# A change to a kernel

A Trainium2 kernel in raw Bass. Each change is traced through the code before it is run; then its result is given, and at the end why.

## The inputs

From the reference program:

~~~python
D_MODEL = 1024
BATCH = 1
SEQ = 1024
DEPTH = 1
N_MEM = 256
D_MIX = D_MODEL
RET_WIDTH = D_MIX // 2
RET_HEADS = 4
RET_HEAD_DIM = RET_WIDTH // RET_HEADS
POOL_WIDTH = D_MIX - RET_WIDTH
POOL_WINDOWS = (2, 4, 8, 16)
POOL_GROUP = POOL_WIDTH // len(POOL_WINDOWS)
IN_COLS = 4 * RET_WIDTH + POOL_WIDTH
CHUNK = 128
ROPE_BASE = 10000.0
XA_HEADS = 4
XA_HEAD_DIM = D_MODEL // XA_HEADS
D_FF = ((8 * D_MODEL // 3 + 255) // 256) * 256
CONV_WIDTH = 3
EPS = 1e-6
DEPTH_2 = 2
N_A_LAYERS = DEPTH_2 // 2
N_B_LAYERS = DEPTH_2 - N_A_LAYERS
HEAD_DIM = 128
GDN_HEADS = D_MODEL // HEAD_DIM
GDN_DK = HEAD_DIM
GDN_DV = HEAD_DIM
GDN_WIDTH = GDN_HEADS * HEAD_DIM
CONV_K = 4
CHUNK_2 = 64
FOX_HEADS = D_MODEL // HEAD_DIM
FOX_WIDTH = FOX_HEADS * HEAD_DIM
Q_BLOCK = 128
_drawn_inputs = setup_inputs
def setup_inputs(seed=0):
    out = dict(first_inputs(seed))
    for name, value in second_inputs(seed + 1).items():
        if name != "x":
            out[name + "_2"] = value
    return out
def setup_inputs(seed=0):
    import zlib
    import numpy as np
    out = dict(_drawn_inputs(seed))
    spreads = {}
    factors = {'ret_gn_g': 5.262,
     'xa_norm_g': 8.0,
     'mem_norm_g': 8.0,
     'ffn_norm_g': 3.037,
     'ffn_conv_b': 6.038,
     'kv_k_norm_2': 3.038,
     'fox_q_norm_2': 4.098}
    for name, (base, spread) in spreads.items():
        noise = np.random.default_rng([zlib.crc32(name.encode()), seed]).standard_normal(out[name].shape)
        drawn = base * np.exp(spread * noise) if base else spread * noise
        out[name] = __import__('jax').numpy.asarray(drawn.astype(out[name].dtype))
    for name, factor in factors.items():
        out[name] = (out[name] * factor).astype(out[name].dtype)
    return out
~~~

## The kernel

This version passes the check below. Parts that the changes do not touch are left out, as marked.

~~~python
import math
from contextlib import ExitStack
import numpy as np
import concourse.bass as bass
from concourse import mybir
F32 = mybir.dt.float32
F32R = mybir.dt.float32r
I32 = mybir.dt.int32
ALU = mybir.AluOpType
ACT = mybir.ActivationFunctionType
AX_X = mybir.AxisListType.X
P = 128
S = 1024
D = 1024
KT = D // P
HALF = 512
NB = S // P
EPS = 1e-6
N_MEM = 256
RET_HEADS, RET_DH = 4, 128
# ... lines 21 to 24 left out
PAIRS = D_FF // P
FF_STEPS = PAIRS // 2
# ... lines 27 to 30 left out
BLK = 16
# ... lines 32 to 41 left out
T_GDN = T_FF + 2 * PAIRS + 2 * FF_STEPS
# ... lines 43 to 45 left out
FO_A = 3
# ... lines 47 to 69 left out
FO_TURN, FO_SLABS, FO_GROUPS = half_plan(FO_A)
# ... lines 71 to 89 left out
VEC_AT, _n = {}, 0
for _name, _width in VEC_NAMES:
    VEC_AT[_name] = _n
    _n += _width
VEC_COLS = _n
# ... lines 95 to 123 left out
def build(nc, w_stream, x_t, mem_t, positions, vecs, rows, small_w, pool_w, consts, x_spill, c_rows, out):
    ctx = ExitStack()
    with ctx:
        def sb(name, shape, dt=F32):
            return ctx.enter_context(nc.sbuf_tensor(name, shape, dt))
        def sem(name):
            return ctx.enter_context(nc.semaphore(name))
# ... lines 131 to 133 left out
        const = sb("const", [P, CONST_COLS])
        vec = sb("vec", [P, VEC_COLS])
        row = sb("row", [P, N_SMALL])
        poolw = sb("poolw", [P, 4, P])
        small_raw = sb("small_raw", [P, KT, N_SMALL])
        small_hi = sb("small_hi", [P, KT, N_SMALL], F32R)
        small_lo = sb("small_lo", [P, KT, N_SMALL], F32R)
        tiny = sb("tiny", [P, 16, 64])
        stat = sb("stat", [P, 32])
        by_head = sb("gdn_cols", [P, 2, 7, NB])
        rn = sb("rstd_cols", [P, 8 * NB])
        state = sb("state", [P, P])
        rhs_r = sb("rhs_r", [P, P])
# ... lines 147 to 152 stand in the diff
        H = sb("head", [P, 4, S])
        N = sb("norm", [P, 4, S])
        with nc.sbuf_tensor("yt", [P, KT, S], F32) as yt:
            pass
        with nc.sbuf_tensor("memx", [P, KT, N_MEM], F32) as memx, \
                nc.sbuf_tensor("mem_hi", [P, KT, N_MEM], F32R) as mem_hi, \
                nc.sbuf_tensor("mem_lo", [P, KT, N_MEM], F32R) as mem_lo, \
# ... lines 160 to 166 left out
        X = xres[:, :, :].rearrange("p k s -> p (k s)")
# ... lines 168 to 170 left out
        GP0, GP1 = X[:, 0:S + 3], X[:, S + 3:2 * (S + 3)]
        G0 = 2 * (S + 3)
        AT, MT, TI, TT, V_RAW = [X[:, G0 + i * S:G0 + (i + 1) * S] for i in range(5)]
# ... lines 174 to 176 left out
        SQ, SQ_PAD = BLK * BLK, BLK * (BLK + 1)
        blocks = const[0:N_BLK, CONST_AT["dmat"]:CONST_AT["dmat"] + 2 * SQ_PAD + HALF]
        B_MT, B_TT, B_PROD = blocks[:, 0:SQ_PAD], blocks[:, SQ_PAD:2 * SQ_PAD], blocks[:, 2 * SQ_PAD:]
# ... lines 180 to 191 left out
        R_FIN, R_TMP = rn[:, 5 * NB:6 * NB], rn[:, 6 * NB:7 * NB]
# ... lines 193 to 197 left out
        POOL_U, POOL_B = [X[:, 5 * S + i * W_POOL:5 * S + (i + 1) * W_POOL] for i in range(2)]
        POOL_C, POOLED = Nf[:, 0:W_POOL], Nf[:, W_POOL:W_POOL + S]
        FP = S + 2
        gp = [ctx.enter_context(nc.psum_tensor(f"gemm{i}", [P, S], F32)) for i in range(2)]
        ps = [ctx.enter_context(nc.psum_tensor(f"small{i}", [P, S], F32)) for i in range(2)]
        pa, pb = ps[0][:, :], ps[1][:, :]
# ... lines 204 to 206 left out
        def vc(name, i):
            return vec[:, VEC_AT[name] + i:VEC_AT[name] + i + 1]
        def chunks(ap):
            return ap.rearrange("p (n c) -> p n c", c=P)
        def ck(ap, n):
            return ap[:, n * P:(n + 1) * P]
        def over(ap, n):
            return ap.rearrange("p (a c) -> p a c", a=1).broadcast_to([P, n, P])
        ident, ones, triu = cn("ident"), cn("ones"), cn("triu")
# ... lines 216 to 219 left out
        spilled, stored = sem("spilled"), sem("stored")
# ... lines 221 to 224 left out
        tile_out, tile_added = sem("tile_out"), sem("tile_added")
        sq_ready, sq_added = sem("sq_ready"), sem("sq_added")
        norm_mm, norm_root, norm_scaled = sem("norm_mm"), sem("norm_root"), sem("norm_scaled")
        norm_rstd, norm_wide, wide_out = sem("norm_rstd"), sem("norm_wide"), sem("wide_out")
        post_scaled, fin_scaled = sem("post_scaled"), sem("fin_scaled")
# ... lines 230 to 239 left out
        pads_zero, pool_in, pool_mm, pool_y = sem("pads_zero"), sem("pool_in"), sem("pool_mm"), sem("pool_y")
# ... lines 241 to 245 left out
        down_mm, down_ev = sem("down_mm"), sem("down_ev")
        gates_mm, gates_out, gates_e, gates_ready = sem("gates_mm"), sem("gates_out"), sem("gates_e"), sem("gates_ready")
# ... lines 248 to 251 left out
        zeroed, planes_zero = sem("zeroed"), sem("planes_zero")
# ... lines 253 to 272 left out
        RET, GDN, FOX = RET_HEADS, GDN_HEADS, FOX_HEADS
        NMIX, NMEM, NXA, NFF, NFIN, NGDN, NGP, NFOX, NFP = range(9)
# ... lines 275 to 278 left out
        F_MM, F_OUT, F_E, F_READY = 2, 2, 2, 1
        C_MM, C_MOVED = 2, 16 * NB
# ... lines 281 to 286 stand in the diff
            return N_GROUPS * min(max(s - GO_FROM, 0), GO_TO - GO_FROM) // (GO_TO - GO_FROM) if w == GDN else 0
        RISE = {1: 10, 2: 6, 3: 3}
# ... lines 289 to 299 left out
        def fo_units(lo, hi):
            return [(m, c, f) for _, m, k, c, f in FO_GROUPS[lo:hi]
# ... lines 302 to 312 stand in the diff
        def gdn_dst(h, j):
            return (H[:, h % 2, :], yt[:, h, :], V_RAW)[j]
        GDN_TILE = (1, 0, 2, 3)
# ... lines 316 to 319 left out
        def _(sp):
            sp.dma_start(raw[0][:, :, :], w_stream[0]).then_inc(w_loaded[0], 16)
            for k in range(KT):
                if k == 1:
                    sp.dma_start(raw[1][:, :, :], w_stream[1]).then_inc(w_loaded[1], 16)
                sp.dma_start(xres[:, k, :], x_t[k]).then_inc(x_loaded[k], 16)
# ... lines 326 to 333 left out
            for n in range(T_FOX - T_GDN):
                t, src = T_GDN + n, T_GDN + n
                if t < T_GO:
                    src = T_GDN + n // 4 * 4 + GDN_TILE[n % 4]
                sp.wait_ge(w_split, t - 1)
                sp.dma_start(raw[t % 2][:, :, :], w_stream[src]).then_inc(w_loaded[t % 2], 16)
                if n == 3:
# ... lines 341 to 347 stand in the diff
                if n % 4 == 3 and 0 < n // 4 < GDN:
                    h = n // 4
                    sp.wait_ge(inv_x_mm, len(LEVELS) * h)
                    sp.dma_start(TI, g_row(h)).then_inc(rows_in, 16)
                h = (n - 5) // 4
                if n % 4 == 1 and 0 <= h < GDN:
# ... lines 354 to 359 left out
                    sp.dma_start(B_MT[:, 0:SQ].rearrange("p (r c) -> p r c", c=BLK), diagonal(mt_plane)).then_inc(diag_in, 16)
                if n % 4 == 2 and 0 <= h < GDN:
                    sp.wait_ge(diag_inv, h + 1)
                    sp.dma_start(diagonal(t_plane), B_T.rearrange("p (r c) -> p r c", c=BLK)).then_inc(t_out, 16)
                    sp.dma_start(diagonal(tt_plane), B_TT[:, 0:SQ].rearrange("p (r c) -> p r c", c=BLK)).then_inc(tt_out, 16)
                    sp.wait_ge(gd_attn, h + 1)
                    sp.wait_ge(t_out, 16 * (h + 1))
                    sp.dma_start(chunks(TI), whole(t_plane)).then_inc(ti_in, 16)
# ... lines 368 to 388 left out
        def _(pool):
# ... lines 390 to 410 left out
            gain = vec[:, VEC_AT["kv_g"]:VEC_AT["kv_g"] + KT].rearrange("p (k a) -> p k a", a=1)
# ... lines 412 to 432 left out
            def fox_slot(i, j):
                t, s, name = T_FOX + j, j % 2, ("kv_g", "fox_g", "kv_g", "fox_g")[j]
                gain = vec[:, VEC_AT[name]:VEC_AT[name] + KT].rearrange("p (k a) -> p k a", a=1)
# ... lines 436 to 464 left out
        def _(pe):
            mm = nc.tensor.matmul
# ... lines 467 to 540 left out
            def half_groups(lo, hi):
                for i in range(lo, hi):
                    slab, m, k, c, f = FO_GROUPS[i]
                    d, e, at = slab // KT % 2, slab % KT, half(c)
                    fresh_tile = e == 0 and (i == 0 or FO_GROUPS[i - 1][0] != slab)
                    first = k == 0 or (f is not None and m < FO_A)
# ... lines 547 to 549 left out
                    if f is None:
                        b = m % 2
                        if first and c == 0 and m >= 2:
                            pe.wait_ge(tile_out, EV_FO + m - 1)
                    else:
# ... lines 555 to 563 stand in the diff
                    if fresh_tile and slab:
                        head.then_inc(pe_slot, 1)
                    mm(gp[b][:, at], whi[d][:, e, :], hlo[:, k, at], start=False, stop=False)
                    last = mm(gp[b][:, at], wlo[d][:, e, :], hhi[:, k, at], start=False, stop=done)
                    if i == len(FO_GROUPS) - 1:
                        last.then_inc(pe_slot, 1)
# ... lines 570 to 576 stand in the diff
                last.then_inc(norm_mm, 1)
            def half_spread(c):
                pe.wait_ge(norm_rstd, S_FP + 1 + c)
                for n in range(4 * c, 4 * c + 4):
                    last = nc.tensor.transpose(ck(pa, n), R_TMP[:, n:n + 1].broadcast_to([P, P]), ident)
                last.then_inc(norm_wide, 1)
            def token_sums(dst, src):
                for n in range(NB):
                    last = mm(dst[:, n:n + 1], ck(src, n), ones[:, 0:1], start=True, stop=True)
                return last
            def spread(dst, cols):
                for n in range(NB):
                    last = nc.tensor.transpose(ck(dst, n), cols[:, n:n + 1].broadcast_to([P, P]), ident)
                return last
            def norm_sum(j, width=S):
                pe.wait_ge(sq_added, KT * (j + 1))
                src = N[:, 2, :] if j != NMEM else H[:, 1, 0:N_MEM]
# ... lines 594 to 596 left out
                last.then_inc(norm_mm, 1)
# ... lines 598 to 783 left out
            pe.wait_ge(tile_added, 2 * KT)
            def ff_start(s):
                if s == 25:
                    pe.wait_ge(sq_added, KT * (NFF + 1))
                    token_sums(pa[:, 0:NB], N[:, 2, :]).then_inc(norm_mm, 1)
# ... lines 789 to 800 left out
            with pe.Fori(1, FF_STEPS // 2) as r:
                for b in range(2):
# ... lines 803 to 809 stand in the diff
                    for c in range(0, S, HALF):
                        last = dot3(pa[0:c1 - c0, c:c + HALF], small_hi[:, k, c0:c1], small_lo[:, k, c0:c1],
                                    hhi[:, k, c:c + HALF], hlo[:, k, c:c + HALF], k == 0, k == KT - 1)
                last.then_inc(done, 1)
            def narrow_turn(w, src, done):
                for n in range(NB):
# ... lines 816 to 839 stand in the diff
            def even(ap, b):
                return ap.rearrange("p (a two b) -> p a two b", two=2, b=b)[:, :, 0, :]
            def gdn_chunk(g, n, step):
                u, k = NB * g + n, H[:, g % 2, :]
                if step == 0 and n:
                    pe.wait_ge(ch_s, u)
                    mm(pa[:, 0:P], ck(k, n), state[:, :], start=True, stop=True).then_inc(ch_ks, 1)
                if step == 1:
                    pe.wait_ge(ch_r, u + 1)
                    mm(pa[:, HALF:HALF + P], ck(TT, n), rhs_r[:, :], start=True, stop=True).then_inc(ch_vn_mm, 1)
                    if n:
                        mm(ck(pb, n), state[:, :], ck(N[:, 1, :], n), start=True, stop=False)
                if step == 2:
                    pe.wait_ge(ch_vn, u + 1)
                    mm(ck(pb, n), v_new[:, :], ck(AT, n), start=(n == 0), stop=True)
                    mm(pa[:, P:2 * P], ck(N[:, 2, :], n), v_new[:, :], start=True, stop=True).then_inc(ch_s_mm, 1)
# ... lines 856 to 981 left out
            pe.wait_ge(sq_added, KT * (NGP + 1))
            token_sums(pa[:, 0:NB], N[:, 2, :]).then_inc(norm_mm, 1)
            pe.wait_ge(norm_rstd, S_GP + 1)
            spread(pa, R_TMP).then_inc(norm_wide, 1)
            def fox_start(s):
                if s == 31:
                    narrow(N_AB, N_SMALL, gates_mm)
                if s == 33:
# ... lines 990 to 996 stand in the diff
                    pe.wait_ge(gates_out, F_OUT + 2)
                    spread(pb, R_H).then_inc(norm_wide, 1)
                if s == 44:
                    pe.wait_ge(wide_out, 4)
                    pe.wait_ge(gates_ready, F_READY + 1)
                    mm(pb[:, 0:64], triu, tiny[:, 11, :], start=True, stop=True)
                    mm(pb[:, 64:128], ones, tiny[:, 11, :], start=True, stop=True).then_inc(cum_mm, 1)
# ... lines 1004 to 1094 left out
        def _(act):
            A = nc.scalar.activation
            steps = [0]
            def done(ins):
                steps[0] += 1
                ins.then_inc(act_step, 1)
            def settle():
                act.wait_ge(act_step, steps[0])
            def square(j, k, src):
                n = KT * j + k
                if n >= 2:
                    act.wait_ge(sq_added, n - 1)
                A(squares(j, k), src, ACT.Square).then_inc(sq_ready, 1)
            def root(j, width=S):
                act.wait_ge(norm_mm, j + 1)
                dst = N[:, 3, :] if j != NMEM else H[:, 1, N_MEM:2 * N_MEM]
                A(dst, pa[:, 0:width], ACT.Sqrt, bias=eps[:, 0:1], scale=1.0 / D).then_inc(norm_root, 1)
            def hi_parts(p, srcs, dst, waits=None, free=None):
                for k in range(KT):
# ... lines 1114 to 1117 left out
                    A(dst[:, k, :], srcs(k), ACT.Copy).then_inc(h_hi_done, 1)
            def evac(t, ev, dst, b, func=ACT.Copy, width=S):
                act.wait_ge(pe_slot, t + 1)
                A(dst, gp[b][:, 0:width], func).then_inc(tile_out, 1)
            def part_out(order, lo, hi, n):
                for m in parts_done(order, lo, hi):
                    act.wait_ge(share_mm, (PART + KT - 1) * n + m + 1)
                    A(yt[:, m, :], gp[m % 2][:, :], ACT.Copy).then_inc(tile_out, 1)
            def shares_out(ev, n, norm):
                for f, m in enumerate(FINAL):
                    if f < 2:
                        act.wait_ge(share_mm, (PART + KT - 1) * n + PART + f + 1)
                        A(yt[:, m, :], gp[m % 2][:, :], ACT.Copy).then_inc(tile_out, 1)
                        act.wait_ge(tile_out, ev + PART + f + 1)
                    else:
# ... lines 1133 to 1141 stand in the diff
                        act.wait_ge(share_mm, FO_MM + m + 1)
                        A(yt[:, m, :], gp[m % 2][:, :], ACT.Copy).then_inc(tile_out, 1)
                        continue
                    if m < FO_A:
                        act.wait_ge(share_added, FO_ADDED + FO_A * c + m + 1)
                    else:
                        if (c, f) == (1, KT - 1):
                            act.wait_ge(pe_slot, T_END)
                        else:
                            act.wait_ge(share_mm, FO_MM + FO_A + KT * c + f + 1)
                        A(yt[:, m, half(c)], gp[(FO_A + f) % 2][:, half(c)], ACT.Copy).then_inc(tile_out, 1)
                        act.wait_ge(tile_out, EV_FO + FO_A + (KT - FO_A) * c + m - FO_A + 1)
                    half_square(m, c, f)
            def half_root(c):
                act.wait_ge(norm_mm, NFP + 1 + c)
                A(R_TMP[:, 4 * c:4 * c + 4], pa[:, c * HALF:c * HALF + 4], ACT.Sqrt, bias=eps[:, 0:1],
                  scale=1.0 / D).then_inc(norm_root, 1)
# ... lines 1159 to 1170 left out
            def ret_tile(h, j):
                t = T_RET + 4 * h + j
                if j < 2:
                    dst = (yt[:, h, :], H[:, h % 2, :])[j]
# ... lines 1175 to 1255 left out
            for i, (kind, m) in enumerate(MIX_OUT):
# ... lines 1257 to 1259 left out
                else:
# ... lines 1261 to 1264 left out
                    dst = Nf[:, m * N_MEM:(m + 1) * N_MEM] if m < KT else \
# ... lines 1266 to 1272 left out
            for w in range(XA_HEADS + 1):
                g, h = w - 1, w
                for s in range(33):
# ... lines 1276 to 1291 left out
                    if s % 16 == 2:
# ... lines 1293 to 1295 left out
                        for q in range(4):
                            last = A(H[:, 2, q * N_MEM:(q + 1) * N_MEM], pa[:, q * N_MEM:(q + 1) * N_MEM], ACT.Exp,
                                     bias=stat[:, 4 + q:5 + q], scale=R_H2[:, 4 * f + q:4 * f + q + 1], accum_out=stat[:, 8 + q:9 + q])
# ... lines 1299 to 1321 left out
            A(R_H, pa[:, 0:NB], ACT.Sqrt, bias=eps[:, 0:1], scale=1.0 / D).then_inc(norm_root, 1)
# ... lines 1323 to 1334 left out
            with act.Fori(1, FF_STEPS // 2) as r:
                for b in range(2):
                    up(2 * r + b, b)
            up(FF_STEPS - 1, 0)
            act.wait_ge(fin_scaled, 1)
            for k in range(KT):
                act.wait_ge(down_ev, 8 * (FF_STEPS - 1) + k + 1)
                if k == 0:
# ... lines 1343 to 1356 stand in the diff
            A(WIDE_GDN, pb, ACT.Copy).then_inc(wide_out, 1)
            def gdn_gates():
# ... lines 1359 to 1363 left out
                done(A(tiny[:, 3, :], tiny[:, 3, :], ACT.Exp, scale=-1.0))
                done(A(tiny[:, 6, :], tiny[:, 6, :], ACT.Exp, scale=-1.0))
                done(A(row[:, 0:GDN], row[:, 0:GDN], ACT.Exp))
                settle()
                A(tiny[:, 3, :], tiny[:, 3, :], ACT.Ln, bias=1.0).then_inc(gates_e, 1)
# ... lines 1369 to 1383 left out
            def gdn_tile(h, j):
# ... lines 1385 to 1395 left out
                A(gdn_dst(h, j), (GP0, GP1)[n % 2][:, 3:3 + S], ACT.Copy,
                  scale=vc("gdn_w", (3 * 3 + GDN_TILE[j]) * GDN + h)).then_inc(gd_tap3, 1)
# ... lines 1398 to 1437 left out
            def gdn_back(g, w, s):
# ... lines 1439 to 1460 left out
                if s >= at and (s - at) % 3 == 1 and (s - at) // 3 < NB:
# ... lines 1462 to 1466 left out
                    A(v_new[:, :], pa[:, HALF:HALF + P], ACT.Copy, scale=by_head[:, g % 2, BETA_RK, n:n + 1]).then_inc(ch_vn, 1)
# ... lines 1468 to 1471 left out
                if s == at + 2:
                    act.wait_ge(gd_o, g + 1)
                    A(N[:, 2, :], yt[:, g, :], ACT.Square).then_inc(y_squared, 1)
                if s == at + 7:
                    act.wait_ge(go_scaled, g + 1)
                    A(R_O, R_O, ACT.Sqrt, bias=eps[:, 0:1], scale=1.0 / GDN_DK).then_inc(y_root, 1)
            for w in range(GDN + 1):
                for s in range(65):
# ... lines 1480 to 1483 left out
                    if w:
# ... lines 1485 to 1495 stand in the diff
            def tokens_root(j, cols):
                act.wait_ge(norm_mm, j + 1)
                A(cols, pa[:, 0:NB], ACT.Sqrt, bias=eps[:, 0:1], scale=1.0 / D).then_inc(norm_root, 1)
            tokens_root(NGP, R_TMP)
            for k in range(KT):
                act.wait_ge(tile_added, 2 * KT + k + 1)
                if k == 0:
                    act.wait_ge(pe_slot, T_FOX)
# ... lines 1504 to 1510 stand in the diff
                act.wait_ge(fx_y, 2 * k + 2)
                A(hhi[:, k, :], yt[:, k, :], ACT.Copy).then_inc(h_hi_done, 1)
            def hi_half(c):
                act.wait_ge(fx_y, 2 * FOX - 1 + c)
                A(hhi[:, KT - 1, half(c)], yt[:, KT - 1, half(c)], ACT.Copy).then_inc(h_hi_done, 1)
            def fox_rescale(g, q):
                z, sc = 4 * (q % 2), X4(3 + q % 2)[:, 0:(q + 1) * P]
                act.wait_ge(fx_recip, g + 1)
                A(sc, sc, ACT.Copy, scale=stat[:, 15 + z:16 + z]).then_inc(fx_p, 1)
            def fox_exp(g, q):
                z, sc = 4 * (q % 2), X4(3 + q % 2)[:, 0:(q + 1) * P]
                act.wait_ge(fx_s, NB * g + q + 1)
                A(sc, sc, ACT.Exp, bias=stat[:, 14 + z:15 + z], accum_out=stat[:, 15 + z:16 + z]).then_inc(fx_exp, 1)
            def fox_gates():
                act.wait_ge(gates_e, F_E + 1)
                done(A(tiny[:, 3, :], tiny[:, 3, :], ACT.Exp, scale=-1.0))
                settle()
                A(tiny[:, 3, :], tiny[:, 3, :], ACT.Ln, bias=1.0).then_inc(gates_e, 1)
            def fox_square(h, j):
                act.wait_ge(tile_out, EV_FOX + 4 * h + j + 1)
# ... lines 1531 to 1537 stand in the diff
                for s in range(65):
                    if w == FOX and s < KT - 1:
                        hi_y(s)
                    if w == 0 and s == 33:
                        act.wait_ge(gates_mm, F_MM + 1)
                        act.wait_ge(spilled, 2 * 16 * KT)
# ... lines 1544 to 1546 left out
                    if w == 0 and s == 41:
                        tokens_root(NFOX, R_H)
# ... lines 1549 to 1622 left out
        def _(dve):
            V = nc.vector
            steps = [0]
            def done(ins):
                steps[0] += 1
                ins.then_inc(dve_step, 1)
            def settle():
                dve.wait_ge(dve_step, steps[0])
            def add_square(j, k):
                n = KT * j + k
                wide = j != NMEM
                ssq = H[:, 0, :] if j == NXA else N[:, 2, :] if wide else H[:, 1, 0:N_MEM]
                src = squares(j, k)
                dve.wait_ge(sq_ready, n + 1)
                if k == 0:
                    if j:
                        dve.wait_ge(norm_mm, j)
                    V.tensor_copy(ssq, src).then_inc(sq_added, 1)
                else:
                    dve.wait_ge(sq_added, n)
                    V.tensor_tensor(ssq, ssq, src, ALU.add).then_inc(sq_added, 1)
# ... lines 1644 to 1705 left out
            def rope(h, j):
                x = (yt[:, h, :], H[:, h % 2, :])[j]
                scale = (1.0, RET_DH ** -0.5)[j]
# ... lines 1709 to 1749 left out
            def pool(j, win):
# ... lines 1751 to 1759 left out
                src, dst, step = POOL_U, POOL_B, 1
                while step < win:
                    done(V.tensor_tensor(dst[:, PAD:], src[:, PAD:], src[:, PAD - step:W - step], ALU.add))
                    settle()
                    src, dst = dst, (POOL_C if dst is POOL_B else POOL_B)
# ... lines 1765 to 1930 left out
            with dve.Fori(1, FF_STEPS // 2) as r:
                for b in range(2):
# ... lines 1933 to 1938 stand in the diff
            def lo_gained(k):
                dve.wait_ge(h_hi_done, KT * HGDN + k + 1)
                V.scalar_tensor_tensor(hlo[:, k, :], xres[:, k, :], both_g[:, k:k + 1], hhi[:, k, :].bitcast(F32), ALU.mult,
                                       ALU.subtract).then_inc(h_lo_done, 1)
            for m in range(KT):
# ... lines 1944 to 1965 stand in the diff
            V.tensor_tensor(R_H, R_TMP, R_FIN, ALU.mult).then_inc(norm_rstd, 1)
# ... lines 1967 to 1971 left out
            def gdn_gates():
# ... lines 1973 to 1976 left out
                done(V.tensor_tensor(t3(2), ab[:, :, 0:GDN], bias_row(GDN), ALU.add))
# ... lines 1978 to 1981 left out
                done(V.scalar_tensor_tensor(tiny[:, 4, :], tiny[:, 2, :], 0.0, tiny[:, 3, :], ALU.max, ALU.add))
                done(V.tensor_scalar(tiny[:, 6, :], tiny[:, 6, :], 1.0, None, ALU.add))
# ... lines 1984 to 1987 left out
            def gdn_decays():
                dve.wait_ge(gc_out, 1)
                V.tensor_tensor(tiny[:, 9, :], tiny[:, 8, :], tiny[:, 7, :], ALU.subtract).then_inc(gc_diff, 1)
# ... lines 1991 to 2003 stand in the diff
            def gdn_tile(h, j):
# ... lines 2005 to 2008 left out
                dst = (GP0, GP1)[n % 2][:, 3:3 + S] if j < 3 else H[:, 2 + h % 2, :]
                settle()
                V.tensor_tensor(dst, gp[t % 2][:, :], WIDE_GDN, ALU.mult).then_inc(tile_out, 1)
# ... lines 2012 to 2189 left out
                done(V.scalar_tensor_tensor(xres[:, k, :], xres[:, k, :], vc("final_g", k), pb, ALU.mult, ALU.mult))
# ... lines 2191 to 2195 left out
            for w in range(GDN + 1):
                for s in range(65):
# ... lines 2198 to 2205 left out
                        gdn_back(w - 1, w, s)
                    if w < GDN:
# ... lines 2208 to 2216 stand in the diff
                    if f >= 2:
                        if f < KT - 1:
# ... lines 2219 to 2222 left out
                        V.tensor_tensor(yt[:, m, :], yt[:, m, :], gp[m % 2][:, :], ALU.add).then_inc(share_added, 1)
                    if f:
                        add_square(norm, f - 1)
                add_square(norm, KT - 1)
            def post_root(j):
                dve.wait_ge(norm_root, j + 1)
                V.reciprocal(R_TMP, R_TMP).then_inc(norm_rstd, 1)
            def post_scale(k, gain, reload):
                dve.wait_ge(x_loaded[k], reload)
                V.scalar_tensor_tensor(yt[:, k, :], yt[:, k, :], vc(gain, k), pa, ALU.mult, ALU.mult).then_inc(post_scaled, 1)
# ... lines 2233 to 2237 left out
            for k in range(KT + LAG):
                if k < KT:
                    post_scale(k, "gdn_post_g", 48)
# ... lines 2241 to 2247 stand in the diff
                dve.wait_ge(norm_rstd, S_FOX + 1)
                done(V.tensor_tensor(R_H2, R_H, R_H, ALU.mult))
# ... lines 2250 to 2252 left out
                done(V.tensor_tensor(t3(2), t3(0), bias_row(N_AB), ALU.add))
# ... lines 2254 to 2257 left out
            def fox_sums():
# ... lines 2259 to 2266 left out
                V.tensor_tensor(t3(13)[:, 1:NB, :], within[:, 1:NB, :], t3(12)[:, 0:NB - 1, :], ALU.add).then_inc(c_ready, 1)
# ... lines 2268 to 2296 left out
            def fox_gate(g, f):
                cols = slice(f * HALF, (f + 1) * HALF)
                dve.wait_ge(fx_o, NB * g + 4 * f + 4)
# ... lines 2300 to 2306 stand in the diff
                    V.tensor_copy(ssq, src).then_inc(sq_added, 1)
                else:
                    dve.wait_ge(sq_added, n)
                    V.tensor_tensor(ssq, ssq, src, ALU.add).then_inc(sq_added, 1)
            def half_adds(lo, hi):
                for m, c, f in fo_units(lo, hi):
                    if f is None:
                        continue
                    if m < FO_A:
                        dve.wait_ge(share_mm, FO_MM + FO_A + KT * c + f + 1)
                        dve.wait_ge(tile_out, EV_FO + m + 1)
                        V.tensor_tensor(yt[:, m, half(c)], yt[:, m, half(c)], gp[(FO_A + f) % 2][:, half(c)],
                                        ALU.add).then_inc(share_added, 1)
                    if f:
                        half_add_square(c, f - 1)
            def half_rstd(c):
                dve.wait_ge(norm_root, NFP + 1 + c)
                V.reciprocal(R_TMP[:, 4 * c:4 * c + 4], R_TMP[:, 4 * c:4 * c + 4]).then_inc(norm_rstd, 1)
            def half_lo(c):
                dve.wait_ge(h_hi_done, KT * HFO + KT + c)
                V.tensor_tensor(hlo[:, KT - 1, half(c)], yt[:, KT - 1, half(c)], hhi[:, KT - 1, half(c)].bitcast(F32),
                                ALU.subtract).then_inc(h_lo_done, 1)
            def half_scale(c, k):
# ... lines 2330 to 2340 stand in the diff
                    if w == FOX and 1 <= s < KT:
                        lo_part(HFO, s - 1, yt[:, s - 1, :], hhi, hlo)
# ... lines 2343 to 2346 left out
                    if h < FOX and s == 64:
# ... lines 2348 to 2352 left out
                        V.tensor_tensor(H[:, 2 + h % 2, :], gp[t % 2][:, :], WIDE_FOX, ALU.mult).then_inc(tile_out, 1)
# ... lines 2354 to 2360 left out
                    if h == FOX:
# ... lines 2362 to 2365 left out
                            half_add_square(0, KT - 1)
                        if s == 48:
# ... lines 2368 to 2375 stand in the diff
                        if h:
                            dve.wait_ge(fx_wide, h)
# ... lines 2378 to 2389 left out
                    if s == 58:
                        dve.wait_ge(rows_moved, C_MOVED + 16 * (NB + h + 1))
                        done(V.tensor_tensor(chunks(X4(2)), chunks(X4(1)), over(cn("future"), NB), ALU.add))
# ... lines 2393 to 2402 left out
            half_add_square(1, KT - 1)
# ... lines 2404 to 2411 stand in the diff
    a = {name: np.asarray(value) for name, value in inputs.items()}
# ... lines 2413 to 2420 left out
    w_in, gdn_in = tiles(a["w_in"][0]), tiles(a["gdn_w_in_2"][0][:, :4 * D])
    kv, fox_in = tiles(a["kv_w_2"][:, :2 * D]), tiles(a["fox_w_in_2"][0])
# ... lines 2423 to 2466 left out
~~~

## The check

Each version is built for the chip and then run in the instruction-level simulator with its race detector on. The run must end, and the outputs must be finite and agree with the reference within bounds. A version can fail by a data race, a semaphore race, a deadlock, NaN or inf, wrong values, a read of memory that it has not written, or a refusal by the build. The simulator fills memory that was never written with NaN and refuses most reads of bytes that still belong to an earlier tile.

## Change 1, to the kernel above

~~~diff
--- before.py
+++ after.py
@@ -147,6 +147,7 @@
         v_new = sb("v_new", [P, P])
         eps, unit_col = sb("eps", [P, 1]), sb("unit_col", [P, 1])
         both_g = sb("both_g", [P, KT])
+        sum_w = sb("sum_w", [P, KT, 2])
         hhi = sb("h_hi", [P, KT, S], F32R)
         hlo = sb("h_lo", [P, KT, S], F32R)
         xres = sb("xres", [P, KT, S])
@@ -281,6 +282,9 @@
         XO_EARLY = 2 * 2 * (KT - 2)
         N_GROUPS = 2 * KT * (KT - 1)
         OUT_POOL = 5
+        SUM_PE = 4
+        SQ_FIN, SQ_FOX, SQ_FP = KT * NFIN, KT * NFOX, KT * (NFP + 1)
+        ACC = {0: H[:, 2, :], 1: H[:, 3, :]}
         FO_FROM, FO_TO = 4, 67
         GO_FROM, GO_TO = 1, 62
         def go_groups(w, s):
@@ -302,11 +306,13 @@
                     if (c == 1 and k == KT - 2 if f is None else k == KT - 1)]
         def half(c):
             return slice(c * HALF, (c + 1) * HALF)
+        def half_squares(c, f):
+            return gp[f % 2][:, half(1 - c)] if c or f < KT - 2 else N[:, f % 2, half(c)]
         def parts_done(order, lo, hi):
             return [m for m in range(PART) if lo <= 2 * order.index((m, KT - 2)) + 1 < hi]
         def squares(j, k):
             if j == NMEM:
-                return H[:, 0, (k % 2) * N_MEM:(k % 2 + 1) * N_MEM]
+                return pb[:, (k % 2) * HALF:(k % 2) * HALF + N_MEM]
             return N[:, 2 + k % 2, :] if j == NXA else N[:, k % 2, :]
         def cols_of_head(h, i, n):
             return by_head[:, h % 2, i:i + n, :].rearrange("p a n -> p (a n)")
@@ -341,7 +347,7 @@
                     sp.wait_ge(zeroed, 1)
                     sp.dma_start(whole(t_plane), chunks(TI)).then_inc(planes_zero, 16)
                     sp.dma_start(whole(tt_plane), chunks(TI)).then_inc(planes_zero, 16)
-                if n == 5:
+                if n == 4:
                     sp.wait_ge(rows_moved, 16 * NB)
                     sp.wait_ge(planes_zero, 32)
                     sp.dma_start(TI, g_row(0)).then_inc(rows_in, 16)
@@ -555,9 +561,11 @@
                         b = (FO_A + f) % 2
                         if first and f < 2:
                             pe.wait_ge(tile_out, EV_FO + FO_A + f - 1)
-                        elif first and FO_TURN[f - 2] < FO_A:
+                        if c and first and f < 2:
+                            pe.wait_ge(sq_added, SQ_FP + KT - 2)
+                        elif first and f >= 2 and FO_TURN[f - 2] < FO_A:
                             pe.wait_ge(share_added, FO_ADDED + FO_A * c + FO_TURN[f - 2] + 1)
-                        elif first:
+                        elif first and f >= 2:
                             pe.wait_ge(tile_out, EV_FO + FO_A + (KT - FO_A) * c + FO_TURN[f - 2] - FO_A + 1)
                     pe.wait_ge(h_lo_done, KT * HFO + (k + 1 if k < KT - 1 else KT + c))
                     head = mm(gp[b][:, at], whi[d][:, e, :], hhi[:, k, at], start=first, stop=False)
@@ -570,7 +578,7 @@
                     elif done and (f is not None or c == 1):
                         last.then_inc(share_mm, 1)
             def half_sums(c):
-                pe.wait_ge(sq_added, KT * (NFP + 1 + c))
+                pe.wait_ge(sq_added, SQ_FP + KT * (c + 1))
                 for n in range(4 * c, 4 * c + 4):
                     at = c * HALF + n % 4
                     last = mm(pa[:, at:at + 1], ck(N[:, 2, :], n), ones[:, 0:1], start=True, stop=True)
@@ -803,7 +811,6 @@
                     up_at(2 * r + b + 1)
                     down_at(2 * r + b, b, 12 * r + (6 * b + T_FF + 8))
             down_at(FF_STEPS - 1, (FF_STEPS - 1) % 2, T_GDN - 2)
-            pe.wait_ge(down_ev, 8 * FF_STEPS)
             def narrow(c0, c1, done):
                 pe.wait_ge(small_split, 1)
                 for k in range(KT):
@@ -816,24 +823,34 @@
                     last = nc.tensor.transpose(pb[:, n * w:(n + 1) * w], ck(src[0:w, :], n), ident[0:w, 0:w])
                 last.then_inc(done, 1)
             def gdn_start(s):
-                if s == 30:
-                    pe.wait_ge(sq_added, KT * (NGDN + 1))
-                    token_sums(pa[:, 0:NB], N[:, 2, :])
-                    token_sums(pa[:, NB:2 * NB], N[:, 3, :]).then_inc(norm_mm, 2)
-                if s == 31:
+                if 1 <= s <= SUM_PE:
+                    k = s - 1
+                    if k == 0:
+                        pe.wait_ge(down_ev, 8 * FF_STEPS - 1)
+                        pe.wait_ge(fin_scaled, 1)
+                    pe.wait_ge(sq_ready, SQ_FIN + k + 1)
+                    for n in range(NB):
+                        mm(pa[:, 2 * n:2 * n + 2], ck(N[:, k, :], n), sum_w[:, k, :], start=(k == n == 0), stop=False)
+                if s == 13:
+                    pe.wait_ge(sq_added, SQ_FIN + 2 * KT)
+                    for n in range(NB):
+                        for j in range(2):
+                            last = mm(pa[:, 2 * n + j:2 * n + j + 1], ck(ACC[j], n), ones[:, 0:1], start=False, stop=(n == NB - 1 and j == 1))
+                    last.then_inc(norm_mm, 2)
+                if s == 17:
                     pe.wait_ge(norm_rstd, S_GDN + 1)
                     spread(pb, R_H).then_inc(norm_wide, 1)
-                if s == 36:
+                if s == 19:
                     narrow(0, N_AB, gates_mm)
-                if s == 38:
+                if s == 24:
                     pe.wait_ge(wide_out, 3)
                     pe.wait_ge(gates_out, 1)
                     narrow_turn(N_AB, N[:, 1, :], gates_mm)
-                if s == 46:
+                if s == 34:
                     pe.wait_ge(gates_ready, 1)
                     mm(pb[:, 0:64], triu, tiny[:, 5, :], start=True, stop=True)
                     mm(pb[:, 64:128], ones, tiny[:, 5, :], start=True, stop=True).then_inc(cum_mm, 1)
-                if s == 49:
+                if s == 38:
                     pe.wait_ge(gc_out, 1)
                     nc.tensor.transpose(pb[0:64, 128:256], tiny[:, 7, :], ident).then_inc(cum_mm, 1)
             NL = len(LEVELS)
@@ -990,7 +1007,7 @@
                     pe.wait_ge(gates_out, F_OUT + 1)
                     narrow_turn(FOX, X4(4), gates_mm)
                 if s == 40:
-                    pe.wait_ge(sq_added, KT * (NFOX + 1))
+                    pe.wait_ge(sq_added, SQ_FOX + 2 * KT)
                     token_sums(pa[:, 0:NB], N[:, 2, :]).then_inc(norm_mm, 1)
                 if s == 41:
                     pe.wait_ge(norm_rstd, S_FOX + 1)
@@ -1133,9 +1150,9 @@
                         act.wait_ge(share_added, PART * n + f - 1)
                     square(norm, f, yt[:, m, :])
             def half_square(m, c, f):
-                n = KT * NFP + KT * c + f
+                n = SQ_FP + KT * c + f
                 act.wait_ge(sq_added, n - 1)
-                A(N[:, f % 2, half(c)], yt[:, m, half(c)], ACT.Square).then_inc(sq_ready, 1)
+                A(half_squares(c, f), yt[:, m, half(c)], ACT.Square).then_inc(sq_ready, 1)
             def half_out(lo, hi):
                 for m, c, f in fo_units(lo, hi):
                     if f is None:
@@ -1343,14 +1360,15 @@
                     act.wait_ge(pe_slot, T_GDN - 2)
                 A(hhi[:, k, :], xres[:, k, :], ACT.Copy, scale=both_g[:, k:k + 1]).then_inc(h_hi_done, 1)
                 act.dma_start(x_spill[k], xres[:, k, :]).then_inc(spilled, 16)
-            for k in range(KT):
-                square(NFIN, k, xres[:, k, :])
-            for k in range(KT):
-                n = KT * NGDN + k
-                act.wait_ge(sq_added, n - 1)
-                A(N[:, k % 2, :], xres[:, k, :], ACT.Square, scale=vc("final_g", k)).then_inc(sq_ready, 1)
+                if k < SUM_PE:
+                    A(N[:, k, :], xres[:, k, :], ACT.Square).then_inc(sq_ready, 1)
+            for i in range(2 * (KT - SUM_PE)):
+                k, c = SUM_PE + i // 2, i % 2
+                if i >= 2:
+                    act.wait_ge(sq_added, SQ_FIN + i - 1)
+                A(pb[:, half(c)], xres[:, k, half(c)], ACT.Square).then_inc(sq_ready, 1 if k < KT - 1 or c == 0 else SUM_PE + 1)
             act.wait_ge(norm_mm, NGDN + 1)
-            A(R_FIN, pa[:, 0:NB], ACT.Sqrt, bias=eps[:, 0:1], scale=1.0 / D).then_inc(norm_root, 1)
+            A(R_FIN, pa[:, 0:2 * NB].rearrange("p (n j) -> p n j", j=2)[:, :, 0], ACT.Sqrt, bias=eps[:, 0:1], scale=1.0 / D).then_inc(norm_root, 1)
             act.wait_ge(fin_scaled, 2)
             A(R_TMP, R_TMP, ACT.Sqrt, bias=eps[:, 0:1], scale=1.0 / D).then_inc(norm_root, 1)
             act.wait_ge(norm_wide, W_GDN + 1)
@@ -1485,11 +1503,11 @@
                         gdn_back(w - 1, w, s)
                     if w < GDN:
                         gdn_front(w, s)
-                    if w == 0 and s == 36:
+                    if w == 0 and s == 24:
                         gdn_gates()
-                    if w == 0 and s == 46:
+                    if w == 0 and s == 34:
                         gdn_decays()
-                    if w == 0 and s == 49:
+                    if w == 0 and s == 38:
                         gdn_rows()
                     part_out(GO_ORDER, go_groups(w, s - 1), go_groups(w, s), 0)
             shares_out(EV_GO, 0, NGP)
@@ -1504,7 +1522,10 @@
                 A(hhi[:, k, :], xres[:, k, :], ACT.Copy).then_inc(h_hi_done, 1)
                 act.dma_start(x_spill[k], xres[:, k, :]).then_inc(spilled, 16)
             for k in range(KT):
-                square(NFOX, k, xres[:, k, :])
+                for c in range(2):
+                    if k:
+                        act.wait_ge(sq_added, SQ_FOX + 2 * (k - 1) + c + 1)
+                    A(pb[:, half(c)], xres[:, k, half(c)], ACT.Square).then_inc(sq_ready, 1)
             def hi_y(k):
                 if k == 0:
                     act.wait_ge(pe_slot, T_FO)
@@ -1531,7 +1552,7 @@
                 if h:
                     act.wait_ge(fx_ss, h)
                 else:
-                    act.wait_ge(sq_added, KT * (NFOX + 1))
+                    act.wait_ge(sq_added, SQ_FOX + 2 * KT)
                 A(N[:, j, :], (H[:, h % 2, :], yt[:, h, :])[j], ACT.Square).then_inc(fx_sq, 1)
             for w in range(FOX + 1):
                 g, h = w - 1, w
@@ -1933,6 +1954,11 @@
                     ff_step(2 * r + b, b, 12 * r + (6 * b + T_FF + 2))
             ff_step(FF_STEPS - 1, 0, T_FF + 6 * (FF_STEPS - 1) + 2)
             dve.wait_ge(tile_out, EV_GDN)
+            done(V.memset(sum_w[:, :, :], 1.0))
+            settle()
+            gain = vec[:, VEC_AT["final_g"]:VEC_AT["final_g"] + KT].rearrange("p (k a) -> p k a", a=1)
+            done(V.tensor_tensor(sum_w[:, :, 1:2], gain, gain, ALU.mult))
+            settle()
             V.tensor_tensor(both_g[:, :], vec[:, VEC_AT["final_g"]:VEC_AT["final_g"] + KT],
                             vec[:, VEC_AT["gdn_g"]:VEC_AT["gdn_g"] + KT], ALU.mult).then_inc(fin_scaled, 1)
             dve.wait_ge(fin_scaled, 1)
@@ -1944,22 +1970,34 @@
                 down_add(FF_STEPS - 1, T_GDN - 2, m)
                 if m:
                     lo_gained(m - 1)
-            lo_gained(KT - 1)
-            for j, ssq in ((NFIN, N[:, 2, :]), (NGDN, N[:, 3, :])):
-                for k in range(KT):
-                    n = KT * j + k
-                    dve.wait_ge(sq_ready, n + 1)
-                    dve.wait_ge(sq_added, n)
-                    if k:
-                        V.tensor_tensor(ssq, ssq, N[:, k % 2, :], ALU.add).then_inc(sq_added, 1)
-                    else:
-                        V.tensor_copy(ssq, N[:, k % 2, :]).then_inc(sq_added, 1)
+            for i in range(2 * (KT - SUM_PE)):
+                k, c = SUM_PE + i // 2, i % 2
+                dve.wait_ge(sq_ready, SQ_FIN + SUM_PE + i + 1)
+                settle()
+                if i < 2:
+                    done(V.tensor_copy(ACC[0][:, half(c)], pb[:, half(c)]))
+                    last = V.tensor_scalar(ACC[1][:, half(c)], pb[:, half(c)], sum_w[:, k, 1:2], None, ALU.mult)
+                else:
+                    done(V.tensor_tensor(ACC[0][:, half(c)], ACC[0][:, half(c)], pb[:, half(c)], ALU.add))
+                    dve.wait_ge(sq_added, SQ_FIN + i - 1)
+                    last = V.scalar_tensor_tensor(ACC[1][:, half(c)], pb[:, half(c)], sum_w[:, k, 1:2], ACC[1][:, half(c)],
+                                                  ALU.mult, ALU.add)
+                last.then_inc(sq_added, 1 if i < 2 * (KT - SUM_PE) - 1 else 2 * SUM_PE + 1)
+                if i == 3:
+                    lo_gained(KT - 1)
+            dve.wait_ge(spilled, 16 * KT)
+            V.memset(GP0[:, 0:3], 0.0)
+            V.memset(GP1[:, 0:3], 0.0).then_inc(pads_zero, 1)
+            V.memset(TI, 0.0).then_inc(zeroed, 1)
+            done(V.memset(B_TT, 0.0))
+            settle()
+            done(V.memset(B_TT.rearrange("p (a x) -> p a x", x=BLK + 1)[:, :, 0:1], 1.0))
             dve.wait_ge(norm_root, NFIN + 1)
             done(V.reciprocal(R_FIN, R_FIN))
             settle()
             done(V.tensor_tensor(R_TMP, R_FIN, R_FIN, ALU.mult))
             settle()
-            V.tensor_tensor(R_TMP, R_TMP, pa[:, NB:2 * NB], ALU.mult).then_inc(fin_scaled, 1)
+            V.tensor_tensor(R_TMP, R_TMP, pa[:, 0:2 * NB].rearrange("p (n j) -> p n j", j=2)[:, :, 1], ALU.mult).then_inc(fin_scaled, 1)
             dve.wait_ge(norm_root, NGDN + 1)
             done(V.reciprocal(R_TMP, R_TMP))
             settle()
@@ -1991,13 +2029,6 @@
                 dve.wait_ge(gc_out, 2)
                 V.tensor_scalar(tiny[:, 10, :], tiny[:, 10, :], -1.0, None, ALU.mult).then_inc(gc_ready, 1)
                 dve.wait_ge(gc_ready, 1)
-            dve.wait_ge(spilled, 16 * KT)
-            V.memset(GP0[:, 0:3], 0.0)
-            V.memset(GP1[:, 0:3], 0.0).then_inc(pads_zero, 1)
-            V.memset(TI, 0.0).then_inc(zeroed, 1)
-            done(V.memset(B_TT, 0.0))
-            settle()
-            done(V.memset(B_TT.rearrange("p (a x) -> p a x", x=BLK + 1)[:, :, 0:1], 1.0))
             NL = len(LEVELS)
             def even(ap, b):
                 return ap.rearrange("p (a two b) -> p a two b", two=2, b=b)[:, :, 0, :]
@@ -2208,9 +2239,9 @@
                         gdn_front(w, s)
                     if w == GDN and s == 53:
                         gdn_gate(GDN - 1)
-                    if w == 0 and s == 36:
+                    if w == 0 and s == 24:
                         gdn_gates()
-                    if w == 0 and s == 46:
+                    if w == 0 and s == 34:
                         gdn_decays()
             def add_shares(t0, ev, n, norm):
                 for f, m in enumerate(FINAL):
@@ -2241,7 +2272,14 @@
                 if k >= LAG:
                     lo_part(HFOX, k - LAG, xres[:, k - LAG, :], hhi, hlo)
             for k in range(KT):
-                add_square(NFOX, k)
+                for c in range(2):
+                    dve.wait_ge(sq_ready, SQ_FOX + 2 * k + c + 1)
+                    if k == 0:
+                        dve.wait_ge(norm_mm, NFOX)
+                        V.tensor_copy(N[:, 2, half(c)], pb[:, half(c)]).then_inc(sq_added, 1)
+                    else:
+                        dve.wait_ge(sq_added, SQ_FOX + 2 * (k - 1) + c + 1)
+                        V.tensor_tensor(N[:, 2, half(c)], N[:, 2, half(c)], pb[:, half(c)], ALU.add).then_inc(sq_added, 1)
             def fox_gates():
                 dve.wait_ge(norm_root, NFOX + 1)
                 V.reciprocal(R_H, R_H).then_inc(norm_rstd, 1)
@@ -2300,7 +2338,7 @@
                 dve.wait_ge(z_gate, Y_FOX + g + 1)
                 V.tensor_tensor(yt[:, g, cols], pb[:, HALF:S], H[:, 2 + g % 2, cols], ALU.mult).then_inc(fx_y, 1)
             def half_add_square(c, f):
-                n, ssq, src = KT * NFP + KT * c + f, N[:, 2, half(c)], N[:, f % 2, half(c)]
+                n, ssq, src = SQ_FP + KT * c + f, N[:, 2, half(c)], half_squares(c, f)
                 dve.wait_ge(sq_ready, n + 1)
                 if f == 0:
                     dve.wait_ge(norm_mm, NFP)
@@ -2330,11 +2368,12 @@
                 if k == 0:
                     dve.wait_ge(norm_wide, W_FP + 1 + c)
                 dve.wait_ge(x_loaded[k], 64)
-                V.scalar_tensor_tensor(yt[:, k, half(c)], yt[:, k, half(c)], vc("fox_post_g", k), pa[:, half(c)],
+                dst = yt[:, k, half(c)] if c and k < OUT_POOL else pb[:, half(k % 2)]
+                V.scalar_tensor_tensor(dst, yt[:, k, half(c)], vc("fox_post_g", k), pa[:, half(c)],
                                        ALU.mult, ALU.mult).then_inc(post_scaled, 1)
             def half_x(c, k):
                 dve.wait_ge(post_scaled, KT * (1 + c) + k + 1)
-                V.tensor_tensor(xres[:, k, half(c)], xres[:, k, half(c)], yt[:, k, half(c)], ALU.add).then_inc(tile_added, 1)
+                V.tensor_tensor(xres[:, k, half(c)], xres[:, k, half(c)], pb[:, half(k % 2)], ALU.add).then_inc(tile_added, 1)
             for w in range(FOX + 1):
                 g, h = w - 1, w
                 for s in range(65):
@@ -2368,8 +2407,7 @@
                             half_rstd(0)
                         if 52 <= s < 52 + KT:
                             half_scale(0, s - 52)
-                        if 53 <= s < 53 + KT:
-                            half_x(0, s - 53)
+                            half_x(0, s - 52)
                         continue
                     if s == 48:
                         dve.wait_ge(fx_ss, h + 1)
@@ -2404,8 +2442,8 @@
             half_rstd(1)
             for k in range(KT):
                 half_scale(1, k)
-            for k in range(OUT_POOL, KT):
-                half_x(1, k)
+                if k >= OUT_POOL:
+                    half_x(1, k)
 def kernel(**inputs):
     from concourse import bacc
     from concourse.bass_utils import run_bass_kernel_spmd
~~~

### Trace

1. Hunks in order.
   - New SBUF `sum_w` [P, 8, 2] F32, 64 bytes per partition.
   - Constants `SUM_PE`, `SQ_FIN`, `SQ_FOX`, `SQ_FP`, and `ACC` = H[:, 2], H[:, 3].
   - `half_squares` moves final-norm squares into `gp`; NMEM squares move into `pb`.
   - SP loads `TI` at n == 4.
   - `half_groups` and `half_sums` get new waits.
   - PE drops one `down_ev` wait. `gdn_start` sums squares in `pa` with `sum_w` and moves from s 30..49 to s 1..38.
   - The `fox_start` threshold changes.
   - ACT: `half_square`, the NFIN/NGDN squares, NFOX squares in `pb` halves, and gate positions.
   - DVE: fills `sum_w`, accumulates into ACC, moves the memsets earlier, adds NFOX halves, and sends `half_scale`/`half_x` through `pb`.

2. Counts. The indices are NFIN=4, NGDN=5, NGP=6, NFOX=7, NFP=8. So SQ_FIN=32, SQ_FOX=56 and SQ_FP=72.
   - `sq_ready` in the first phase: 4 PE squares, 7 single increments, then SUM_PE+1=5, so 32+16=48.
   - `sq_added`: 7 singles, then 2*4+1=9, so 48.
   - NGP takes both to 56. NFOX now has 16 half squares, giving 72. The two final halves give 80 and 88, which `SQ_FP + KT * (c + 1)` expects. The counts close.

3. Ring of `pb` halves, i=0..7. ACT at i=2 waits `sq_added` 33, which is i=0 done; at i=7 it waits 38, which is i=5 done. DVE at i=0 waits `sq_ready` 37 and at i=7 waits 44, met by the jump to 48.
   - Does the DVE read of ACC follow its write? `settle()` at i covers the ACC[0] write of i-2, and `sq_added` 32+i-1 covers the ACC[1] write of i-2.
   - Each operation has one PSUM input, which is legal for VectorE. Closed.

4. `sum_w`: `memset`, `settle`, column 1 written, `settle`, then `fin_scaled` 1. PE waits `fin_scaled` 1 at s=1, so both columns exist before its first read.

5. PSUM accumulation in `pa`. `start=(k == n == 0)` is true once. The Trainium skill's PSUM page says that such a matmul clears the whole bank's bits on the quadrants written, and that later matmuls overwrite where the bit is clear and add where it is set.
   - n=1, k=0 overwrites columns 2:4; k=1 adds.
   - At s=13, column 2n gets ACC[0] and 2n+1 gets ACC[1], which was weighted by `sum_w[:, k, 1:2]`. The j=0 and j=1 strided reads match, and `norm_mm` rises by 2 to 6.
   - The printed `gdn_start` has no other `pa` write between s=1 and s=13. At w=0 no first tile is finished before s=16, so earlier front work there has no input.

6. Is `pa` or `pb` still being read by `down_add`? PE waits 8*FF_STEPS-1, leaving only the last m. ACT enters the `pb` loop only after k=7 waited `8 * (FF_STEPS - 1) + 8`, the full count. If m alternates `pa`, `pb`, the last sits in `pb`, so both are free. The bank choice of `down_at` is left out.

7. N rows 0..3 are now written as early as `down_ev` for m=0, rather than after all eight. Could the final down matmuls still read N? The printed `hhi`/`hlo` operands are F32R tensors, while N is F32, and the FF product buffers are in omitted lines. DVE temporaries would be consumed before its own `down_ev`. No printed line shows a conflict.

8. The moved memsets touch X columns in k=0, 1, 4, 5. ACT's reads are over, because DVE passed `sq_ready` 44, which only the last square's increment completes. The spill reads are over by `spilled, 16 * KT`, and DVE's own `lo_gained(7)` ran at i=3. That call needs only `h_hi_done`, which ACT raised before its squares, so PE's wait for `hlo` forms no cycle.

9. Earlier gates. The s=17 wait on `norm_rstd` follows the ACT and DVE reads of `pa`, so `narrow` at s=19 may overwrite it. `wide_out` 3 protects `pb` before the transposes at s=24. ACT and DVE enter the gates at s=24; up to then only tile 0 is complete, and its WIDE factor comes before both loops.
   - SP at n=4 waits `rows_moved`, produced at s=38, which lies in tile 2; tiles up to 4 have already been issued. No cycle. `planes_zero` 32 still precedes the overwrite of TI.

10. NFOX in `pb`. The last ACT square (k=7, c=1) waits 56+12+2=70, so the last two DVE reads are unconfirmed there. At s=33 `narrow_turn` writes `pb` after `gates_out` only. Is it ordered after DVE's read of k=7, c=0?
    - The h=0 `fox_square` waits `SQ_FOX + 2 * KT`. Tile 0 must leave gp[0] before tile 2 at s=32. If ACT squares it before s=33, its in-order queue puts `gates_out` after 72; if DVE evacuates tile 0, PE's wait for that evacuation orders it as well. The call position is left out, but either route closes it. The later `spread(pb, R_H)` follows the explicit 72 wait at s=40.

11. Final norm. In c=0, output uses gp[..] half 0 and squares f=0..5 use half 1; f=6, 7 use N. In c=1, PE writes half 1 and squares use half 0.
    - PE for c=1, f=0 or 1 waits 72+6=78, so squares 0..5 have been read. Those adds need units only up to c=0, f=6, all issued earlier.
    - ACT's c=1, f=0 square overwrites gp[0] half 0, which held c=0, f=7 (b=(3+7)%2=0). ACT has copied it, or waited `share_added`, earlier in its own order. f=6 in gp[1] closes likewise.
    - A half is 512 fp32, one 2 KiB bank, so simultaneous accesses use different banks. Reuse f against f-2 is held by `sq_added` n-1. The new `f >= 2` guards keep FO_TURN[f-2] from a negative index.

12. `half_scale` to `pb`: c=0 always, c=1 only for k>=5. `half_x` runs for exactly those k and waits `post_scaled` at once. The Pool part keeps `yt` for k<5. k and k+2 share a bank, with the DVE read of k issued ahead of the `post_scaled` increment that `half_x(k + 1)` waits for before the rewrite; `half_x(k)` reads pb as its only PSUM input. By s=52 head 7's attention should be out of `pb`, though its exact positions are omitted.

13. NMEM squares at `pb` columns 0:256 and 512:768 sit in separate banks; the two-deep wait in `square` and the wait in `add_square` order reuse. What else PE keeps in `pb` at that moment is in omitted lines; nothing printed contradicts it.

14. Weighing. No certain fault was found: counts agree, the accumulation bits are right, and the rings close. The riskiest access is the PE write of gp half 1 at c=1, closed by `pe.wait_ge(sq_added, SQ_FP + KT - 2)`. Residual risk is a data race on `pb` (NMEM, NFOX tail) or on N in the FF tail, where lines are omitted. The forecast is a pass.

Verdict before the run: it passes the check (chance of passing: 73 in 100).

### Result

The version failed with a data race.

~~~text
PsumBankConflict: PSUM bank conflict (core 0): PE WRITE(small1) and the earlier DVE READ(small1) both use PSUM bank 6, partitions 0-31, and nothing orders them: the earlier instruction is DVE instruction #1409 and engine PE is only synchronized with DVE instructions through #1408.
Prior Instruction I-18401 : DVE TensorTensor wait:S[sq_added]>=69 out=[dt.float32@norm_set+2048:[[4096, 128], [1, 512]]] in=[dt.float32@norm_set+2048:[[4096, 128], [1, 512]], dt.float32@small1_set:[[1024, 128], [1, 512]]] op=AluOpType.add  update:S[sq_added]++1
Current Instruction I-9858 :  PE Matmult wait:S[gates_out]>=3 out=[dt.float32@small1_set:[[1024, 128], [1, 8]]] in=[dt.float32@const_set:[[1924, 8], [1, 8]], dt.float32@xres_set+4096:[[8192, 8], [1, 128]]] start_tensor_calc=True stop_tensor_calc=True is_transpose=True tile_size=(32, 128) tile_position=(0, 0) 
~~~

## Trying a fix

PE's `small1` write, waiting `gates_out` 3, is the first transpose of `narrow_turn(FOX, X4(4), gates_mm)` at s == 33. The DVE add waits `sq_added` 69, which is 56 + 2*6 + 0 + 1: NFOX k=7, c=0, reading the first half of `pb`. Its own increment makes 71. The change moved those squares from N into `pb`, but PE waits 72 only at s == 40. Step 10 asked about this pair and closed it through a tile evacuation or ACT's queue; the run shows PE synchronized only through DVE #1408, one instruction short. A repair can give PE a count of at least 71 before the transposes. Waiting for 72 there also covers c=1. The other printed reuse, `spread(pb, R_H)` in `gdn_start`, already follows the `sq_added` 48 wait.

~~~diff
--- before.py
+++ after.py
@@ -1006,4 +1006,5 @@
                 if s == 33:
                     pe.wait_ge(gates_out, F_OUT + 1)
+                    pe.wait_ge(sq_added, SQ_FOX + 2 * KT)
                     narrow_turn(FOX, X4(4), gates_mm)
                 if s == 40:
~~~

At 72 both halves of the last NFOX square have been read, so the transposes cannot meet them. ACT and DVE issue these squares and adds before their fox loops, and their `norm_mm` 7 is raised by PE before `fox_start`, so the wait forms no cycle. No count or space changes. The remaining risk is a later fault that this one hid, in the squares placed in `gp` or in `half_scale` writing `pb`, where some lines are left out. Chance of passing: 80 in 100.

The patched version passed the check.

The run confirms that the added wait removes the reported conflict and that no later check fails; the patched version was not run on a chip. The patch cures the fault. It also orders `narrow_turn` after the last add, that of c=1, which reads the other bank; 71 would do for the bank that `narrow_turn` writes. "The other printed reuse" is too narrow: `narrow_turn` at s == 24 also writes `pb`, after the same wait for 48.

## Why change 1 failed

The deciding rule, from the message and the Trainium skill's PSUM page, is that two engines on one bank and quadrant must be ordered. Before the change these squares lay in `N`, so no NFOX add read `pb` and `narrow_turn` needed no count from `sq_added`.

On a chip, the page gives `PSUM_COLLISION` and wrong data for an overlap, and a transpose landing first would overwrite squares. Whether the two meet in time was not run.

The trace in hindsight. Step 10 went wrong. It asked about the exact pair, found that ACT's wait stops at 70, then claimed "either route closes it". It listed only ACT squaring tile 0 before s=33, or DVE evacuating it. A third case was ignored, and is the likely one: ACT copies tile 0 out and calls `fox_square` only after raising `gates_out`. The wait for 72 inside `fox_square` then orders nothing for PE. The step itself admitted "The call position is left out", yet closed the question.

The arithmetic in step 10 is right, but the printed waits gave no proof: on PE the highest printed `sq_added` wait before the write is 56, from `KT * (NGP + 1)`. Step 14 repeats the error in "the rings close", although it names the NFOX tail as a residual risk. The accesses doubted in steps 12 and 13 are unchanged in the patched version, which passed.

To carry over. When a scratch ring moves into a PSUM tensor, check that the next writer on another engine is ordered after the last consumer's read, by a wait for its count or through a chain of waits that includes it. A producer's ring wait that trails by two leaves the final reads uncovered, and an edge resting on an unseen call position does not close the gap.
